# A change to a kernel

A Trainium2 kernel in Tile. Each change is traced through the code before it is run; then its result is given, and at the end why.

## The inputs

From the reference program:

~~~python
D_MODEL = 1024
BATCH = 1
SEQ = 2048
DEPTH = 1
D_SSM = D_MODEL
SSM_HEAD_DIM = 64
SSM_HEADS = D_SSM // SSM_HEAD_DIM
SSM_GROUPS = 2
SSM_STATE = 128
CONV_WIDTH = 5
CHUNK = 128
D_XBC = D_SSM + 2 * SSM_GROUPS * SSM_STATE
ATTN_HEAD_DIM = 64
ATTN_HEADS = D_MODEL // ATTN_HEAD_DIM
ATTN_KV_HEADS = 4
D_ATTN = ATTN_HEADS * ATTN_HEAD_DIM
D_KV = ATTN_KV_HEADS * ATTN_HEAD_DIM
WINDOW = 128
BLOCK = 128
D_MIX = D_SSM + D_ATTN
D_FF = 4 * D_MODEL
EPS = 1e-6
IN_SIZES = (D_SSM, D_XBC, 2 * SSM_HEADS, D_ATTN, D_KV, D_KV)
D_IN = sum(IN_SIZES)
IN_OFFSETS = tuple(int(o) for o in np.cumsum(IN_SIZES)[:-1])
kernel_name = "hybrid_ssd_swa_encoder_layer"
_drawn_inputs = setup_inputs
def setup_inputs(seed: int = 0) -> dict:
    key = jax.random.key(seed)
    ks = jax.random.split(key, 18)
    f32 = jnp.float32
    nrm = lambda k, shape, scale: jax.random.normal(k, shape, f32) * scale
    gain = lambda k, shape: 1.0 + 0.05 * jax.random.normal(k, shape, f32)
    dt0 = jnp.exp(jax.random.uniform(ks[5], (DEPTH, 2, SSM_HEADS), f32,
                                     jnp.log(1e-3), jnp.log(1e-1)))
    dt_bias = dt0 + jnp.log(-jnp.expm1(-dt0))
    a_log = jnp.log(jax.random.uniform(ks[6], (DEPTH, 2, SSM_HEADS), f32, 1.0, 16.0))
    return {
        "x": nrm(ks[0], (BATCH, SEQ, D_MODEL), 1.0),
        "norm_mix_pre": gain(ks[1], (DEPTH, D_MODEL)),
        "w_in": nrm(ks[2], (DEPTH, D_MODEL, D_IN), D_MODEL ** -0.5),
        "conv_w": nrm(ks[3], (DEPTH, CONV_WIDTH, D_XBC), CONV_WIDTH ** -0.5),
        "conv_b": nrm(ks[4], (DEPTH, D_XBC), 0.01),
        "dt_bias": dt_bias,
        "a_log": a_log,
        "d_skip": gain(ks[7], (DEPTH, SSM_HEADS)),
        "ssm_norm": gain(ks[8], (DEPTH, D_SSM)),
        "attn_sink": nrm(ks[9], (DEPTH, ATTN_HEADS), 0.5),
        "w_out": nrm(ks[10], (DEPTH, D_MIX, D_MODEL), D_MIX ** -0.5),
        "norm_mix_post": gain(ks[11], (DEPTH, D_MODEL)),
        "norm_mlp_pre": gain(ks[12], (DEPTH, D_MODEL)),
        "w_up": nrm(ks[13], (DEPTH, D_MODEL, D_FF), D_MODEL ** -0.5),
        "w_down": nrm(ks[14], (DEPTH, D_FF, D_MODEL), D_FF ** -0.5),
        "norm_mlp_post": gain(ks[15], (DEPTH, D_MODEL)),
    }
def setup_inputs(seed=0):
    import zlib
    import numpy as np
    out = dict(_drawn_inputs(seed))
    spreads = {}
    factors = {'conv_b': 4.877, 'd_skip': 3.48, 'attn_sink': 8.0}
    for name, (base, spread) in spreads.items():
        noise = np.random.default_rng([zlib.crc32(name.encode()), seed]).standard_normal(out[name].shape)
        drawn = base * np.exp(spread * noise) if base else spread * noise
        out[name] = __import__('jax').numpy.asarray(drawn.astype(out[name].dtype))
    for name, factor in factors.items():
        out[name] = (out[name] * factor).astype(out[name].dtype)
    return out
~~~

## The kernel

This version passes the check below. Parts that the changes do not touch are left out, as marked.

~~~python
from contextlib import ExitStack
import numpy as np
import concourse.bass as bass
import concourse.tile as tile
from concourse import mybir
F32 = mybir.dt.float32
F32R = mybir.dt.float32r
AF = mybir.ActivationFunctionType
ALU = mybir.AluOpType
PSUM = bass.MemoryType.PSUM
DRAM = bass.MemoryType.DRAM
P = 128
D = 1024
T = 2048
TH = 1024
TB = 512
H = 16
NCH = T // P
EPS = 1e-6
# ... lines 20 to 25 stand in the diff
        self.ctx, self.tc, self.nc, self.a, self.out = ctx, tc, tc.nc, a, out
# ... lines 27 to 35 stand in the diff
        self.d_k = d("dk", [2, 256, T])
        self.d_v = d("dv", [NCH, P, 512])
        self.d_z = d("dz", [8, P, T])
        self.d_xh = d("dxh", [12, P, 130])
        self.d_x = d("dx", [NCH, P, D])
        self.d_bt = d("dbt", [NCH, P, 256])
        self.d_bc = d("dbc", [4, P, T])
        self.d_sm = d("dsm", [NCH, P, 288])
        self.d_pb = d("dpb", [NCH, P, D])
# ... lines 45 to 99 stand in the diff
        return w
    def gemm(self, srcs, acts, evict):
        nc = self.nc
        ws = [self.wchunk(s) for s in srcs]
        nk = 4 * len(ws)
        for b in range(len(acts[0])):
            ps = self.pg.tile([P, TB], F32, tag="g", name="psg")
            for k in range(nk):
                w, s = ws[k // 4], acts[k][b]
                nc.tensor.matmul(ps, w[:, 0, k % 4], s[:, 0], start=k == 0, stop=False)
# ... lines 110 to 157 stand in the diff
        for kc in range(2):
            raw = pool.tile([P, 4, 288], F32, tag="cv", name="dtvr", bufs=6)
            nc.sync.dma_start(raw, a["w_dtv"][kc])
            hi = pool.tile([P, 4, 288], F32R, tag="cv", name="dtvh", bufs=6)
            lo = pool.tile([P, 4, 288], F32R, tag="cv", name="dtvl", bufs=6)
            self.split(hi, lo, raw)
            whi.append(hi)
            wlo.append(lo)
        sm = lambda n: pool.tile([P, 8, 32], F32, tag=n, name=n, bufs=1)
        raw = sm("dtraw")
# ... lines 168 to 178 left out
            v = pool.tile([P, 4, 2, 64], F32R, tag="st", name="vst")
# ... lines 180 to 202 left out
        for c0 in (0, 4):
# ... lines 204 to 221 left out
    def proj_k(self, pool, hf, h):
        nc, a = self.nc, self.a
        for j in range(2):
            def ev(ps, b):
                t0 = hf * TH + b * TB
                hi = pool.tile([P, TB], F32R, tag="st", name="khi")
                lo = pool.tile([P, TB], F32R, tag="st", name="klo")
                self.split(hi, lo, ps)
                nc.sync.dma_start(self.d_k[0, j * P:(j + 1) * P, t0:t0 + TB], hi.bitcast(F32))
                nc.sync.dma_start(self.d_k[1, j * P:(j + 1) * P, t0:t0 + TB], lo.bitcast(F32))
            self.gemm([a["w_in"][28 + j, kc] for kc in range(2)], h, ev)
            yield
    def proj_q(self, pool, hf, h):
        nc, a = self.nc, self.a
        for j in range(8):
            def ev(ps, b):
                t0 = hf * TH + b * TB
                hi = pool.tile([P, TB], F32R, tag="st", name="qhi")
                lo = pool.tile([P, TB], F32R, tag="st", name="qlo")
                sc = self.qs[:, j:j + 1]
                nc.scalar.activation(hi, ps, AF.Copy, scale=sc)
                nc.vector.scalar_tensor_tensor(lo, ps, sc, hi.bitcast(F32), ALU.mult, ALU.subtract)
                nc.sync.dma_start(self.d_q[0, j * P:(j + 1) * P, t0:t0 + TB], hi.bitcast(F32))
# ... lines 245 to 256 stand in the diff
            yield
    def proj_xbc(self, pool, hf, h):
        nc, a = self.nc, self.a
        for j in range(12):
            raw = pool.tile([P, 1156], F32, tag="cv", name="craw", bufs=6)
            if hf:
                n, s0, c0, nch = 896, 126, 9, 7
                nc.vector.memset(raw[:, 1024:1026], 0.0)
            else:
                n, s0, c0, nch = 1152, 0, 0, 9
# ... lines 267 to 287 left out
                    st = pool.tile([P, TB], F32, tag="st", name="xst")
# ... lines 289 to 294 left out
            yield
    def carry_step(self, carry, ps, g, td, first):
        nc = self.nc
        c = carry[:, g * 512:(g + 1) * 512]
        if first:
            nc.vector.tensor_copy(c, ps)
            return
        cv = c.rearrange("p (h d) -> p h d", d=64)
        nc.gpsimd.tensor_mul(cv, cv, td[:, g * 8:(g + 1) * 8, None].broadcast_to([P, 8, 64]))
# ... lines 304 to 310 stand in the diff
    def ssd_back(self, pool):
        nc = self.nc
        carry = pool.tile([P, D], F32, tag="carry", name="carry_b", bufs=1)
        for c in range(NCH - 1, 0, -1):
            X = pool.tile([P, D], F32, tag="X", name="Xb")
            nc.sync.dma_start(X, self.d_x[c])
            bt = pool.tile([P, 256], F32, tag="bt", name="btb")
            nc.sync.dma_start(bt, self.d_bt[c])
            sm = pool.tile([P, 288], F32, tag="sm", name="smb")
            nc.sync.dma_start(sm, self.d_sm[c])
            for g in range(2):
                xw = self.wx(pool, X, sm[:, 48:64], g)
                ps = self.ps("psb")
                nc.tensor.matmul(ps, bt[:, g * P:(g + 1) * P], xw, start=True, stop=True)
# ... lines 325 to 395 stand in the diff
                nc.gpsimd.tensor_mul(v3(y), v3(X[:, gs]), hb(self.dsk))
                nc.vector.tensor_add(y, y, pdiag)
                for ok, state, o in ((c > 0, carry, 0), (c < NCH - 1, None, 16)):
                    if not ok:
                        continue
                    po = self.ps("pso")
# ... lines 402 to 408 stand in the diff
                    nc.tensor.matmul(ps, bt[:, g * P:(g + 1) * P], xw, start=True, stop=True)
                    self.carry_step(carry, ps, g, sm[:, 64:80], c == 0)
                yield
                sz = pool.tile([P, 4, P], F32, tag="sz", name="sz")
                nc.sync.dma_start(sz, self.d_z[4 * g:4 * g + 4, :, c * P:(c + 1) * P].rearrange("j p t -> p j t"))
                pt = self.ps("pst")
                for i in range(4):
# ... lines 416 to 421 stand in the diff
        for n in blocks:
            kb0, kb1 = max(n - 1, 0), min(n + 1, NCH - 1) + 1
            nk = kb1 - kb0
            W = nk * P
            bias = self.bias[:, (kb0 - n + 1) * P:(kb0 - n + 1) * P + W]
            for g in range(4):
                kt = []
# ... lines 429 to 442 left out
                for r in range(4):
# ... lines 444 to 451 left out
                    p4.append(p)
                hs = slice(g * 4, g * 4 + 4)
                nc.vector.tensor_mul(m[:, 0], m[:, 0], self.hc[:, 0, hs])
                nc.vector.tensor_add(m[:, 1], m[:, 0], self.sink[:, hs])
                nc.scalar.activation(m[:, 1], m[:, 1], AF.Exp)
                for r in range(4):
                    hd = g * 4 + r
                    nc.scalar.activation(p4[r][:, :W], p4[r][:, :W], AF.Exp, bias=m[:, 0, r:r + 1],
                                         scale=float(np.float32(SLOPES[hd])), accum_out=m[:, 2, r:r + 1])
# ... lines 461 to 467 stand in the diff
                    pt = self.ps("pspt")
                    for r in range(4):
                        nc.tensor.transpose(pt[:, r * P:(r + 1) * P], p4[r][:, kb * P:(kb + 1) * P], self.ident)
                    hl = pool.tile([P, 2, TB], F32R, tag="pt", name="pt")
# ... lines 472 to 478 stand in the diff
                for rr in range(2):
                    nc.sync.dma_start(
# ... lines 481 to 546 stand in the diff
                    nc.vector.tensor_sub(s[:, 1], t, s[:, 0].bitcast(F32))
                    sl.append(s)
# ... lines 549 to 628 stand in the diff
    tri = np.stack([s <= l, s >= l, s > l, s < l], 1).astype(f)
    mask = np.stack([np.where(s <= l, 0, NEG), np.where(s >= l, 0, NEG)], 1).astype(f)
    q, k = np.arange(P)[:, None], np.arange(3 * P)[None, :]
    dist = np.abs(k - P - q)
    bias = np.where(dist <= P, -dist, NEG).astype(f)
    p = np.arange(P)
    row = np.zeros((P, 19), f)
    row[:, 0] = np.where(p % 32 >= 16, -1, 0)
    row[:, 1] = (p % 64 < 32)
    row[:, 2] = (p % 64 >= 32)
    row[:, 3:] = (p[:, None] % 16) == np.arange(16)[None, :]
    sl = np.array(SLOPES, f)
    qs = np.zeros((P, 8), f)
    for j in range(8):
# ... lines 643 to 650 stand in the diff
def _arrays(x, norm_mix_pre, w_in, conv_w, conv_b, dt_bias, a_log, d_skip, ssm_norm,
            attn_sink, w_out, norm_mix_post, norm_mlp_pre, w_up, w_down, norm_mlp_post):
# ... lines 653 to 675 stand in the diff
         for n, v in arrays.items()}
    out = nc.dram_tensor("out_dram", (8, P, T), F32, kind="ExternalOutput").ap()
    with tile.TileContext(nc) as tc:
        layer(tc, a, out)
def kernel(**inputs):
    import concourse.bacc as _bacc
    from concourse.bass_utils import run_bass_kernel_spmd as _run
# ... lines 683 to 688 left out
~~~

## The check

Each version is built for the chip and then run in the instruction-level simulator with its race detector on. The run must end, and the outputs must be finite and agree with the reference within bounds. A version can fail by a data race, a semaphore race, a deadlock, NaN or inf, wrong values, a read of memory that it has not written, or a refusal by the build. The simulator fills memory that was never written with NaN and refuses most reads of bytes that still belong to an earlier tile. Tile gives a tile its slot at its first write; tiles of one tag take their slots in the order in which the code first writes them, while other ready work may be reordered; a deadlock over slots is found when the kernel is built.

## Change 1, to the kernel above

~~~diff
--- before.py
+++ after.py
@@ -20,6 +20,9 @@
 NEG = -1e30
 LN_SCALE = 2.0 ** -44
 LN_BIAS = -22.0 * float(np.log(2.0))
+VECS = ("norm_mix_pre", "ssm_norm", "norm_mix_post", "norm_mlp_pre", "norm_mlp_post")
+PACK = (("ident", 128), ("tri", 512), ("bias", 384), ("row", 19), ("qs", 8), ("head", 32), ("conv_w", 60), ("conv_b", 12))
+NPACK = sum(w for _, w in PACK)
 SLOPES = [2.0 ** (-8.0 * (h + 1) / H) for h in range(H)]
 class Layer:
     def __init__(self, ctx, tc, a, out):
@@ -27,9 +30,10 @@
         nc = self.nc
         self.cp = ctx.enter_context(tc.tile_pool(name="const", bufs=1))
         self.wp = ctx.enter_context(tc.tile_pool(name="wts", bufs=1))
-        self.ap_ = ctx.enter_context(tc.tile_pool(name="act", bufs=21))
-        self.pg = ctx.enter_context(tc.tile_pool(name="psg", bufs=3, space=PSUM))
-        self.psd = ctx.enter_context(tc.tile_pool(name="pss", bufs=5, space=PSUM))
+        self.ap_ = ctx.enter_context(tc.tile_pool(name="act", bufs=16))
+        self.tp = ctx.enter_context(tc.tile_pool(name="tmp", bufs=3))
+        self.pg = ctx.enter_context(tc.tile_pool(name="psg", bufs=2, space=PSUM))
+        self.psd = ctx.enter_context(tc.tile_pool(name="pss", bufs=6, space=PSUM))
         dp = ctx.enter_context(tc.tile_pool(name="scr", bufs=1, space=DRAM))
         d = lambda n, s: dp.tile(s, F32, tag=n, name=n)
         self.d_q = d("dq", [2, D, T])
@@ -45,55 +49,65 @@
         self.d_g = d("dg", [8, P, T])
         self.d_y = d("dy", [8, P, T])
         self.d_x2 = d("dx2", [8, P, T])
-        self.consts()
-    def consts(self):
-        nc, a = self.nc, self.a
-        def c(name, shape, src=None):
-            t = self.cp.tile(shape, F32, tag=name, name=name)
-            nc.sync.dma_start(t, a[name] if src is None else src)
-            return t
-        def r(name, src):
-            t = self.cp.tile(list(src.shape), F32R, tag=name, name=name)
-            nc.vector.tensor_copy(t, src)
-            return t
-        self.vec = {n: c(n, [P, 8]) for n in
-                    ("norm_mix_pre", "ssm_norm", "norm_mix_post", "norm_mlp_pre", "norm_mlp_post")}
+        self.d_h = d("dh", [8, P, 2, 2, TB])
+        self.d_mix = d("dmix", [8, P, T])
+        self.d_rr = d("drr", [P, T])
+        self.d_xs = d("dxs", [P, T])
+        self.d_gs = d("dgs", [P, T])
+    def consts_first(self):
+        nc, a = self.nc, self.a
+        v = self.cp.tile([P, 5, 8], F32, tag="vec", name="vec")
+        nc.sync.dma_start(v, a["c_vec"])
+        self.vec = {n: v[:, i] for i, n in enumerate(VECS)}
         self.eps = self.cp.tile([P, 2], F32, tag="eps", name="eps")
         nc.vector.memset(self.eps[:, 0:1], EPS * LN_SCALE)
         nc.vector.memset(self.eps[:, 1:2], LN_BIAS)
         self.ones = self.cp.tile([P, P], F32, tag="ones", name="ones")
         nc.vector.memset(self.ones, 1.0)
-        self.ident = c("c_ident", [P, P])
-        tri = c("c_tri", [P, 4, P])
+    def consts(self):
+        nc, a = self.nc, self.a
+        pk = self.cp.tile([P, NPACK], F32, tag="pack", name="pack")
+        nc.sync.dma_start(pk, a["c_pack"])
+        o = 0
+        v = {}
+        for n, w in PACK:
+            v[n] = pk[:, o:o + w]
+            o += w
+        self.ident = v["ident"]
+        tri = v["tri"].rearrange("p (a l) -> p a l", a=4)
         self.LE, self.GE, self.GT, self.LT = (tri[:, i] for i in range(4))
-        msk = self.wp.tile([P, 4, P], F32, tag="wr", name="msk", bufs=3)[:, :2]
+        self.bias, self.rowc, self.qs = v["bias"], v["row"], v["qs"]
+        self.hc = v["head"].rearrange("p (a h) -> p a h", a=2)
+        self.cw = v["conv_w"].rearrange("p (j k) -> p j k", k=5)
+        self.cb = v["conv_b"]
+        msk = self.wp.tile([P, 4, P], F32, tag="wr", name="msk", bufs=2)[:, :2]
         nc.sync.dma_start(msk, a["c_mask"])
-        self.identr = r("identr", self.ident)
-        self.maskr = r("maskr", msk)
-        self.bias = c("c_bias", [P, 384])
-        self.rowc = c("c_row", [P, 19])
-        self.qs = c("c_qs", [P, 8])
-        self.hc = c("c_head", [P, 2, H])
-        self.cw = c("conv_w", [P, 12, 5])
-        self.cb = c("conv_b", [P, 12])
-        bc = lambda n, w: c(n, [P, w], a[n].broadcast_to([P, w]))
-        self.dtb = bc("dt_bias", 32)
-        self.A = bc("a_log", 32)
-        self.dsk = bc("d_skip", H)
-        self.sink = bc("attn_sink", H)
+        self.identr = self.cp.tile([P, P], F32R, tag="identr", name="identr")
+        nc.vector.tensor_copy(self.identr, self.ident)
+        self.maskr = self.cp.tile([P, 2, P], F32R, tag="maskr", name="maskr")
+        nc.vector.tensor_copy(self.maskr, msk)
+        hp = self.cp.tile([P, 96], F32, tag="hp", name="hp")
+        nc.sync.dma_start(hp, a["c_hp"].broadcast_to([P, 96]))
+        self.dtb, self.A, self.dsk, self.sink = hp[:, 0:32], hp[:, 32:64], hp[:, 64:80], hp[:, 80:96]
         nc.scalar.activation(self.A, self.A, AF.Exp)
         nc.vector.tensor_scalar(self.A, self.A, -1.0, None, ALU.mult)
         self.sinks = self.cp.tile([P, H], F32, tag="sinks", name="sinks")
         nc.vector.tensor_mul(self.sinks, self.sink, self.hc[:, 1])
     def ps(self, name="pss"):
         return self.psd.tile([P, TB], F32, tag="s", name=name)
+    def ld(self, name):
+        return self.tp.tile([P, TB], F32, tag="ld", name=name)
+    def gld(self, src):
+        t = self.tp.tile([P, TB], F32, tag="gl", name="gld")
+        self.nc.sync.dma_start(t, src)
+        return t
     def slot(self, name="slot"):
         return self.ap_.tile([P, 2, TB], F32R, tag="a", name=name)
     def split(self, hi, lo, src):
         self.nc.scalar.copy(hi, src)
         self.nc.vector.tensor_sub(lo, src, hi.bitcast(F32))
     def wchunk(self, src):
-        raw = self.wp.tile([P, 4, P], F32, tag="wr", name="wr", bufs=3)
+        raw = self.wp.tile([P, 4, P], F32, tag="wr", name="wr", bufs=2)
         self.nc.sync.dma_start(raw, src)
         w = self.wp.tile([P, 2, 4, P], F32R, tag="ws", name="ws", bufs=4)
         self.split(w[:, 0], w[:, 1], raw)
@@ -110,48 +124,66 @@
                 nc.tensor.matmul(ps, w[:, 0, k % 4], s[:, 1], start=False, stop=False)
                 nc.tensor.matmul(ps, w[:, 1, k % 4], s[:, 0], start=False, stop=k == nk - 1)
             evict(ps, b)
-    def sumsq(self, pool, srcs):
+    def sqacc(self, srcs):
         nc = self.nc
         acc = None
         for s in srcs:
-            t = pool.tile([P, TB], F32, tag="nt", name="sq")
+            t = self.tp.tile([P, TB], F32, tag="nt", bufs=4, name="sq")
             nc.scalar.activation(t, s, AF.Square)
             if acc is None:
                 acc = t
             else:
                 nc.vector.tensor_add(acc, acc, t)
+        return acc
+    def sumsq(self, srcs):
+        return self.bsum(self.sqacc(srcs))
+    def bsum(self, acc):
         ps = self.ps("ssq")
-        nc.tensor.matmul(ps, self.ones, acc, start=True, stop=True)
+        self.nc.tensor.matmul(ps, self.ones, acc, start=True, stop=True)
         return ps
-    def rsqrt(self, pool, v):
-        nc = self.nc
-        y = pool.tile([P, TB], F32, tag="nt", name="rs_y")
+    def rsqrt(self, v):
+        nc = self.nc
+        y = self.tp.tile([P, TB], F32, tag="nt", bufs=4, name="rs_y")
         nc.scalar.activation(y, v, AF.Ln, scale=LN_SCALE)
         nc.scalar.activation(y, y, AF.Exp, bias=self.eps[:, 1:2], scale=-0.5)
-        t = pool.tile([P, TB], F32, tag="nt", name="rs_t")
+        t = self.tp.tile([P, TB], F32, tag="nt", bufs=4, name="rs_t")
         nc.vector.scalar_tensor_tensor(t, v, -0.5, y, ALU.mult, ALU.mult)
         nc.vector.tensor_mul(t, t, y)
         nc.vector.scalar_tensor_tensor(y, t, 1.5, y, ALU.add, ALU.mult)
         return y
-    def rnorm(self, pool, srcs):
-        v = pool.tile([P, TB], F32, tag="nt", name="rn_v")
-        self.nc.vector.tensor_scalar(v, self.sumsq(pool, srcs), 1.0 / D, EPS, ALU.mult, ALU.add)
-        return self.rsqrt(pool, v)
-    def load_h(self, pool, hf, h):
+    def rnorm(self, srcs):
+        return self.rnorm_ps(self.sumsq(srcs))
+    def rnorm_of(self, acc):
+        return self.rnorm_ps(self.bsum(acc))
+    def rnorm_ps(self, ps):
+        v = self.tp.tile([P, TB], F32, tag="nt", bufs=4, name="rn_v")
+        self.nc.vector.tensor_scalar(v, ps, 1.0 / D, EPS, ALU.mult, ALU.add)
+        return self.rsqrt(v)
+    def load_h(self, pool, hf, h, first=False):
         nc, a = self.nc, self.a
         for b in range(2):
             t0 = hf * TH + b * TB
-            def load(kt):
-                x = pool.tile([P, TB], F32, tag="xin", name="xin", bufs=4)
+            xs = []
+            for kt in range(8):
+                x = pool.tile([P, TB], F32, tag="xin", name="xin", bufs=8)
                 nc.sync.dma_start(x, a["xT"][kt, :, t0:t0 + TB])
-                return x
-            r = self.rnorm(pool, map(load, range(8)))
+                xs.append(x)
+            if first and b == 0:
+                self.consts_first()
+            r = self.rnorm(xs)
             for kt in range(8):
-                x = load(kt)
+                x = xs[kt]
                 nc.vector.scalar_tensor_tensor(x, x, self.vec["norm_mix_pre"][:, kt:kt + 1], r, ALU.mult, ALU.mult)
                 s = self.slot("h")
                 self.split(s[:, 0], s[:, 1], x)
                 h[kt][b] = s
+                if hf:
+                    nc.sync.dma_start(self.d_h[kt, :, b], s.bitcast(F32))
+    def reload_h(self, h):
+        for b in range(2):
+            for kt in range(8):
+                h[kt][b] = s = self.slot("hr")
+                self.nc.sync.dma_start(s.bitcast(F32), self.d_h[kt, :, b])
     def dtv(self, pool, hf, h):
         nc, a = self.nc, self.a
         whi, wlo = [], []
@@ -245,12 +277,12 @@
                 nc.sync.dma_start(self.d_q[1, j * P:(j + 1) * P, t0:t0 + TB], lo.bitcast(F32))
             self.gemm([a["w_in"][20 + j, kc] for kc in range(2)], h, ev)
             yield
-    def proj_z(self, pool, hf, h):
+    def proj_z(self, hf, h):
         nc, a = self.nc, self.a
         for j in range(8):
             def ev(ps, b):
                 t0 = hf * TH + b * TB
-                z = pool.tile([P, TB], F32, tag="st", name="z")
+                z = self.ld("z")
                 nc.scalar.activation(z, ps, AF.Silu)
                 nc.sync.dma_start(self.d_z[j, :, t0:t0 + TB], z)
             self.gemm([a["w_in"][j, kc] for kc in range(2)], h, ev)
@@ -304,7 +336,7 @@
         nc.vector.tensor_add(c, c, ps)
     def wx(self, pool, X, ws, g):
         nc = self.nc
-        xw = pool.tile([P, 8, 64], F32, tag="xw", name="xw", bufs=2)
+        xw = pool.tile([P, 8, 64], F32, tag="xw", name="xw", bufs=1)
         nc.gpsimd.tensor_mul(xw, X[:, g * 512:(g + 1) * 512].rearrange("p (h d) -> p h d", d=64),
                              ws[:, g * 8:(g + 1) * 8, None].broadcast_to([P, 8, 64]))
         return xw.rearrange("p h d -> p (h d)")
@@ -325,71 +357,78 @@
                 self.carry_step(carry, ps, g, sm[:, 80:96], c == NCH - 1)
             nc.sync.dma_start(self.d_pb[c - 1], carry)
             yield
-    def ssd_fwd(self, pool, c0, c1, st):
-        nc = self.nc
-        if c0 == 0:
-            st["carry"] = pool.tile([P, D], F32, tag="carry", name="carry_f", bufs=1)
-        carry = st["carry"]
+    def ssd_prep(self, pool, c):
+        nc = self.nc
         rc = self.rowc
         delta = rc[:, 3:19]
-        for c in range(c0, c1):
-            X = pool.tile([P, D], F32, tag="X", name="X")
-            nc.sync.dma_start(X, self.d_x[c])
-            bt = pool.tile([P, 256], F32, tag="bt", name="bt")
-            nc.sync.dma_start(bt, self.d_bt[c])
-            sm = pool.tile([P, 288], F32, tag="sm", name="sm")
-            nc.sync.dma_start(sm, self.d_sm[c])
-            bc = pool.tile([P, 4, P], F32, tag="bc", name="bc")
-            nc.sync.dma_start(bc, self.d_bc[:, :, c * P:(c + 1) * P].rearrange("j p t -> p j t"))
+        X = pool.tile([P, D], F32, tag="X", name="X")
+        nc.sync.dma_start(X, self.d_x[c])
+        sm = pool.tile([P, 288], F32, tag="sm", name="sm")
+        nc.sync.dma_start(sm, self.d_sm[c])
+        bc = pool.tile([P, 4, P], F32, tag="bc", name="bc")
+        nc.sync.dma_start(bc, self.d_bc[:, :, c * P:(c + 1) * P].rearrange("j p t -> p j t"))
+        bt = pool.tile([P, 256], F32, tag="bt", name="bt")
+        nc.sync.dma_start(bt, self.d_bt[c])
+        pr = self.ps("psr")[:, :P]
+        for o, tri in ((0, self.LE), (64, self.GE)):
+            nc.tensor.matmul(pr[o:o + 32], sm[:, 96 + o:128 + o], tri, start=True, stop=False)
+            nc.tensor.matmul(pr[o:o + 32], sm[:, 224 + o // 2:256 + o // 2], self.ident, start=False, stop=True)
+            nc.tensor.matmul(pr[o + 32:o + 64], sm[:, 128 + o:160 + o], tri, start=True, stop=True)
+        hi = pool.tile([P, P], F32R, tag="r1", name="rhi", bufs=1)
+        nc.scalar.copy(hi, pr)
+        sp = pool.tile([P, P], F32R, tag="r2", name="rsp", bufs=1)
+        nc.vector.scalar_tensor_tensor(sp, hi.bitcast(F32), rc[:, 0:1], pr, ALU.mult, ALU.add)
+        spf = sp.bitcast(F32)
+        lhs = pool.tile([P, P], F32R, tag="r3", name="rlhs", bufs=2)
+        nc.vector.tensor_scalar(lhs, spf, rc[:, 1:2], rc[:, 2:3], ALU.mult, ALU.add)
+        tr = pool.tile([P, P], F32, tag="r4", name="rtr", bufs=1)
+        nc.vector.tensor_scalar(tr, spf, rc[:, 2:3], rc[:, 1:2], ALU.mult, ALU.add)
+        rhs = []
+        for g in range(2):
+            t = pool.tile([P, 8, P], F32R, tag="rhs", name="rrhs", bufs=3)
+            nc.gpsimd.tensor_mul(t, tr[:, None, :].broadcast_to([P, 8, P]),
+                                 delta[:, 8 * g:8 * g + 8, None].broadcast_to([P, 8, P]))
+            rhs.append(t.rearrange("p h l -> p (h l)"))
+        pc = self.ps("pscb")
+        for g in range(2):
+            nc.tensor.matmul(pc[:, g * P:(g + 1) * P], bc[:, g], bc[:, 2 + g], start=True, stop=True)
+        cb = pool.tile([P, 2, P], F32, tag="cb", name="cb", bufs=2)
+        nc.scalar.copy(cb, pc[:, :256].rearrange("p (g l) -> p g l", g=2))
+        return X, sm, bc, bt, lhs, rhs, cb
+    def ssd_fwd(self, pool):
+        nc = self.nc
+        carry = pool.tile([P, D], F32, tag="carry", name="carry_f", bufs=1)
+        nxt = self.ssd_prep(pool, 0)
+        for c in range(NCH):
+            X, sm, bc, bt, lhs, rhs, cb = nxt
             if c < NCH - 1:
                 pb = pool.tile([P, D], F32, tag="pb", name="pb", bufs=1)
                 nc.sync.dma_start(pb, self.d_pb[c])
-            pr = self.ps("psr")[:, :P]
-            for o, tri in ((0, self.LE), (64, self.GE)):
-                nc.tensor.matmul(pr[o:o + 32], sm[:, 96 + o:128 + o], tri, start=True, stop=False)
-                nc.tensor.matmul(pr[o:o + 32], sm[:, 224 + o // 2:256 + o // 2], self.ident, start=False, stop=True)
-                nc.tensor.matmul(pr[o + 32:o + 64], sm[:, 128 + o:160 + o], tri, start=True, stop=True)
-            hi = pool.tile([P, P], F32R, tag="r1", name="rhi", bufs=1)
-            nc.scalar.copy(hi, pr)
-            sp = pool.tile([P, P], F32R, tag="r2", name="rsp", bufs=1)
-            nc.vector.scalar_tensor_tensor(sp, hi.bitcast(F32), rc[:, 0:1], pr, ALU.mult, ALU.add)
-            spf = sp.bitcast(F32)
-            lhs = pool.tile([P, P], F32R, tag="r3", name="rlhs", bufs=1)
-            nc.vector.tensor_scalar(lhs, spf, rc[:, 1:2], rc[:, 2:3], ALU.mult, ALU.add)
-            tr = pool.tile([P, P], F32, tag="r4", name="rtr", bufs=1)
-            nc.vector.tensor_scalar(tr, spf, rc[:, 2:3], rc[:, 1:2], ALU.mult, ALU.add)
-            rhs = pool.tile([P, H, P], F32R, tag="rhs", name="rrhs", bufs=1)
-            nc.gpsimd.tensor_mul(rhs, tr[:, None, :].broadcast_to([P, H, P]),
-                                 delta[:, :, None].broadcast_to([P, H, P]))
-            rhs = rhs.rearrange("p h l -> p (h l)")
-            pc = self.ps("pscb")
-            for g in range(2):
-                nc.tensor.matmul(pc[:, g * P:(g + 1) * P], bc[:, g], bc[:, 2 + g], start=True, stop=True)
-            cb = pool.tile([P, 2, P], F32, tag="cb", name="cb", bufs=1)
-            nc.scalar.copy(cb, pc[:, :256].rearrange("p (g l) -> p g l", g=2))
-            yield
+            gsum = None
             for g in range(2):
                 gs = slice(g * 512, (g + 1) * 512)
                 pdiag = self.ps("psy")
-                for q in (2 * g, 2 * g + 1):
+                for q in range(2):
                     E = []
                     for d in range(2):
                         pu = self.ps("psu")
-                        nc.tensor.matmul(pu, lhs[64 * d:64 * d + 64], rhs[64 * d:64 * d + 64, q * TB:(q + 1) * TB],
+                        nc.tensor.matmul(pu, lhs[64 * d:64 * d + 64], rhs[g][64 * d:64 * d + 64, q * TB:(q + 1) * TB],
                                          start=True, stop=False)
                         nc.tensor.matmul(pu, self.identr, self.maskr[:, d:d + 1].broadcast_to([P, 4, P]),
                                          start=False, stop=True)
-                        e = pool.tile([P, TB], F32, tag="E", name="E", bufs=4)
+                        e = pool.tile([P, TB], F32, tag="E", name="E", bufs=3)
                         nc.scalar.activation(e, pu, AF.Exp)
                         E.append(e)
-                    nc.gpsimd.tensor_add(E[0], E[0], E[1])
+                    nc.vector.tensor_add(E[0], E[0], E[1])
                     Ev = E[0].rearrange("p (h l) -> p h l", l=P)
                     nc.vector.tensor_mul(Ev, Ev, cb[:, g:g + 1].broadcast_to([P, 4, P]))
                     for i in range(4):
-                        h = q * 4 + i
+                        h = g * 8 + q * 4 + i
                         nc.tensor.matmul(pdiag[:, (h % 8) * 64:(h % 8 + 1) * 64], E[0][:, i * P:(i + 1) * P],
                                          X[:, h * 64:(h + 1) * 64], start=True, stop=True)
                     yield
+                if g == 0 and c < NCH - 1:
+                    nxt = self.ssd_prep(pool, c + 1)
                 hb = lambda x: x[:, g * 8:(g + 1) * 8, None].broadcast_to([P, 8, 64])
                 v3 = lambda x: x.rearrange("p (h d) -> p h d", d=64)
                 y = pool.tile([P, 512], F32, tag="y", name="y")
@@ -402,7 +441,7 @@
                     nc.tensor.matmul(po, bc[:, 2 + g], (carry if o == 0 else pb)[:, gs], start=True, stop=True)
                     t = pool.tile([P, 512], F32, tag="yt", name="yt")
                     nc.vector.tensor_mul(v3(t), v3(po), hb(sm[:, o:o + 16]))
-                    nc.gpsimd.tensor_add(y, y, t)
+                    nc.vector.tensor_add(y, y, t)
                 if c < NCH - 1:
                     xw = self.wx(pool, X, sm[:, 32:48], g)
                     ps = self.ps("psf")
@@ -416,6 +455,14 @@
                     nc.tensor.transpose(pt[:, i * P:(i + 1) * P], y[:, i * P:(i + 1) * P], self.ident)
                 nc.vector.tensor_mul(sz, sz, pt.rearrange("p (j t) -> p j t", j=4))
                 nc.sync.dma_start(self.d_g[4 * g:4 * g + 4, :, c * P:(c + 1) * P].rearrange("j p t -> p j t"), sz)
+                sq = pool.tile([P, 4, P], F32, tag="yt", name="gsq")
+                nc.scalar.activation(sq, sz, AF.Square)
+                s = pool.tile([P, P], F32, tag="gsum", name="gsum")
+                nc.vector.reduce_sum(s, sq.rearrange("p j t -> p t j"), axis=mybir.AxisListType.X)
+                if g:
+                    nc.vector.tensor_add(s, s, gsum)
+                    nc.sync.dma_start(self.d_gs[:, c * P:(c + 1) * P], s)
+                gsum = s
                 yield
     def attention(self, pool, blocks):
         nc = self.nc
@@ -461,7 +508,7 @@
                 nc.vector.tensor_add(m[:, 3], m[:, 1], m[:, 2])
                 nc.vector.reciprocal(m[:, 3], m[:, 3])
                 for r in range(4):
-                    nc.gpsimd.tensor_scalar(p4[r][:, :W], p4[r][:, :W], m[:, 3, r:r + 1], 1.0, ALU.mult, ALU.mult)
+                    nc.vector.tensor_scalar(p4[r][:, :W], p4[r][:, :W], m[:, 3, r:r + 1], None, ALU.mult)
                 yield
                 po = self.ps("psav")
                 for kb in range(nk):
@@ -472,7 +519,7 @@
                     self.split(hl[:, 0], hl[:, 1], pt)
                     for s in range(2):
                         nc.tensor.matmul(po, v[:, kb], hl[:, s], start=kb == 0 and s == 0, stop=kb == nk - 1 and s == 1)
-                o = pool.tile([64, 4, P], F32, tag="o", name="o")
+                o = pool.tile([64, 4, P], F32, tag="o", name="o", bufs=1)
                 of = o.rearrange("p r t -> p (r t)")
                 nc.scalar.copy(of, po[64:128])
                 nc.vector.tensor_add(of, of, po[0:64])
@@ -481,66 +528,80 @@
                         self.d_y[2 * g + rr, :, n * P:(n + 1) * P].rearrange("(r d) t -> d r t", d=64),
                         o[:, 2 * rr:2 * rr + 2])
                 yield
-    def tail(self, pool, hf):
-        nc, a = self.nc, self.a
-        t0 = hf * TH
-        tok = lambda b: slice(t0 + b * TB, t0 + (b + 1) * TB)
-        fa = lambda n: [pool.tile([P, 2, TB], F32, tag="f", name=n, bufs=8) for _ in range(8)]
-        act = [[None, None] for _ in range(8)]
+    def load(self, src, name):
+        t = self.ld(name)
+        self.nc.sync.dma_start(t, src)
+        return t
+    def wo_attn_prep(self, b):
+        nc = self.nc
+        act = []
         for kt in range(8):
-            for b in range(2):
-                y = pool.tile([P, TB], F32, tag="ld", name="yld", bufs=3)
-                nc.sync.dma_start(y, self.d_y[kt, :, tok(b)])
-                act[kt][b] = s = self.slot("ya")
-                self.split(s[:, 0], s[:, 1], y)
-        mix = fa("mix")
+            y = self.gld(self.d_y[kt, :, b * TB:(b + 1) * TB])
+            s = self.slot("ya")
+            self.split(s[:, 0], s[:, 1], y)
+            act.append([s])
+        return act
+    def wo_attn(self, b, act):
+        nc, a = self.nc, self.a
         for j in range(8):
-            self.gemm([a["w_out"][j, 2 + kc] for kc in range(2)], act,
-                      lambda ps, b: nc.scalar.copy(mix[j][:, b], ps))
+            def ev(ps, _):
+                t = self.ld("mev")
+                nc.scalar.copy(t, ps)
+                nc.scalar.dma_start(self.d_mix[j, :, b * TB:(b + 1) * TB], t)
+            self.gemm([a["w_out"][j, 2 + kc] for kc in range(2)], act, ev)
             yield
-        act = [[None, None] for _ in range(8)]
+    def wo_ssm_prep(self, b):
+        nc = self.nc
+        tok = slice(b * TB, (b + 1) * TB)
+        r = self.rnorm_ps(self.bsum(self.gld(self.d_gs[:, tok])))
+        act = []
+        for kt in range(8):
+            g = self.gld(self.d_g[kt, :, tok])
+            nc.vector.scalar_tensor_tensor(g, g, self.vec["ssm_norm"][:, kt:kt + 1], r, ALU.mult, ALU.mult)
+            s = self.slot("ga")
+            self.split(s[:, 0], s[:, 1], g)
+            act.append([s])
+        return act
+    def wo_ssm(self, b, act, pool, mix):
+        nc, a = self.nc, self.a
+        for j in range(8):
+            def ev(ps, _):
+                t = pool.tile([P, TB], F32, tag="mix", name="mix")
+                nc.sync.dma_start(t, self.d_mix[j, :, b * TB:(b + 1) * TB])
+                nc.vector.tensor_add(t, t, ps)
+                mix.append(t)
+            self.gemm([a["w_out"][j, kc] for kc in range(2)], act, ev)
+            yield
+    def post(self, b, mix):
+        nc = self.nc
+        tok = slice(b * TB, (b + 1) * TB)
+        r = self.rnorm(mix)
+        for j in range(8):
+            x = self.load(self.a["xT"][j, :, tok], "xld")
+            m = mix[j]
+            nc.vector.scalar_tensor_tensor(m, m, self.vec["norm_mix_post"][:, j:j + 1], r, ALU.mult, ALU.mult)
+            nc.vector.tensor_add(m, m, x)
+            nc.sync.dma_start(self.d_x2[j, :, tok], m)
+        nc.sync.dma_start(self.d_xs[:, tok], self.sqacc(mix))
+    def tok(self, hf, b):
+        return slice(hf * TH + b * TB, hf * TH + (b + 1) * TB)
+    def mlp(self, pool, hf, facc):
+        nc, a = self.nc, self.a
+        h2 = [[None, None] for _ in range(8)]
         for b in range(2):
-            def load(kt):
-                g = pool.tile([P, TB], F32, tag="ld", name="gld", bufs=3)
-                nc.sync.dma_start(g, self.d_g[kt, :, tok(b)])
-                return g
-            r = self.rnorm(pool, map(load, range(8)))
-            for kt in range(8):
-                g = load(kt)
-                nc.vector.scalar_tensor_tensor(g, g, self.vec["ssm_norm"][:, kt:kt + 1], r, ALU.mult, ALU.mult)
-                act[kt][b] = s = self.slot("ga")
-                self.split(s[:, 0], s[:, 1], g)
-        for j in range(8):
-            self.gemm([a["w_out"][j, kc] for kc in range(2)], act,
-                      lambda ps, b: nc.vector.tensor_add(mix[j][:, b], mix[j][:, b], ps))
-            yield
-        h2 = [[None, None] for _ in range(8)]
-        r2 = []
-        for b in range(2):
-            r = self.rnorm(pool, [mix[j][:, b] for j in range(8)])
             for j in range(8):
-                x = pool.tile([P, TB], F32, tag="ld", name="xld", bufs=3)
-                nc.sync.dma_start(x, a["xT"][j, :, tok(b)])
-                m = mix[j][:, b]
-                nc.vector.scalar_tensor_tensor(m, m, self.vec["norm_mix_post"][:, j:j + 1], r, ALU.mult, ALU.mult)
-                nc.vector.tensor_add(m, m, x)
-                nc.sync.dma_start(self.d_x2[j, :, tok(b)], m)
+                m = self.gld(self.d_x2[j, :, self.tok(hf, b)])
                 h2[j][b] = s = self.slot("h2")
                 w = self.vec["norm_mlp_pre"][:, j:j + 1]
                 nc.scalar.activation(s[:, 0], m, AF.Copy, scale=w)
                 nc.vector.scalar_tensor_tensor(s[:, 1], m, w, s[:, 0].bitcast(F32), ALU.mult, ALU.subtract)
-            rr = pool.tile([P, TB], F32, tag="r2", name="r2", bufs=2)
-            y = self.rnorm(pool, [mix[j][:, b] for j in range(8)])
-            nc.vector.tensor_mul(rr, y, y)
-            r2.append(rr)
-        facc = fa("facc")
         for qt in range(4):
             ff = []
             for i in range(8):
                 sl = []
                 def up(ps, b):
-                    s = self.slot("ff") if 2 * i + b < 5 else pool.tile([P, 2, TB], F32R, tag="ff", name="ff", bufs=11)
-                    t = pool.tile([P, TB], F32, tag="ld", name="relu", bufs=3)
+                    s = pool.tile([P, 2, TB], F32R, tag="ff", name="ff", bufs=16)
+                    t = self.ld("relu")
                     nc.scalar.activation(t, ps, AF.Relu)
                     nc.scalar.activation(s[:, 0], t, AF.Square)
                     nc.vector.tensor_mul(t, t, t)
@@ -549,80 +610,127 @@
                 self.gemm([a["w_up"][qt * 8 + i, kc] for kc in range(2)], h2, up)
                 ff.append(sl)
                 yield
-            for j in range(8):
-                def down(ps, b):
-                    f = facc[j][:, b]
-                    if qt == 0:
-                        nc.scalar.copy(f, ps)
-                    else:
-                        nc.vector.tensor_add(f, f, ps)
-                self.gemm([a["w_down"][j, 2 * qt + kc] for kc in range(2)], ff, down)
-                yield
-        for b in range(2):
-            ps = self.sumsq(pool, [facc[j][:, b] for j in range(8)])
-            v = pool.tile([P, TB], F32, tag="nt", name="fv")
-            nc.vector.tensor_mul(v, r2[b], r2[b])
-            nc.vector.tensor_mul(v, v, ps)
-            nc.vector.tensor_scalar(v, v, 1.0 / D, EPS, ALU.mult, ALU.add)
-            r = self.rsqrt(pool, v)
-            nc.vector.tensor_mul(r, r, r2[b])
-            for j in range(8):
-                x = pool.tile([P, TB], F32, tag="ld", name="x2ld", bufs=3)
-                nc.sync.dma_start(x, self.d_x2[j, :, tok(b)])
-                f = facc[j][:, b]
-                nc.vector.scalar_tensor_tensor(f, f, self.vec["norm_mlp_post"][:, j:j + 1], r, ALU.mult, ALU.mult)
-                nc.vector.tensor_add(f, f, x)
-                nc.sync.dma_start(self.out[j, :, tok(b)], f)
-        yield
-def weave(main, sides, ratio=1):
-    import itertools
-    side = itertools.chain(*sides)
-    acc = 0.0
-    for _ in main:
-        acc += ratio
-        while acc >= 1:
-            acc -= 1
-            next(side, None)
-    return side
+            for bs in (((0,), (1,)) if hf and qt == 3 else ((0, 1),)):
+                for j in range(8):
+                    def down(ps, i):
+                        f = facc[j][:, bs[i]]
+                        if qt == 0:
+                            nc.scalar.copy(f, ps)
+                        else:
+                            nc.vector.tensor_add(f, f, ps)
+                    self.gemm([a["w_down"][j, 2 * qt + kc] for kc in range(2)], [[f[b] for b in bs] for f in ff], down)
+                    yield
+                if qt == 1:
+                    for b in range(2):
+                        y = self.rnorm_ps(self.bsum(self.load(self.d_xs[:, self.tok(hf, b)], "xsld")))
+                        nc.vector.tensor_mul(y, y, y)
+                        nc.sync.dma_start(self.d_rr[:, self.tok(hf, b)], y)
+                if qt == 3:
+                    for b in bs:
+                        self.final(hf, b, facc)
+    def final(self, hf, b, facc):
+        nc = self.nc
+        tok = self.tok(hf, b)
+        ps = self.sumsq([facc[j][:, b] for j in range(8)])
+        rr = self.load(self.d_rr[:, tok], "rr")
+        v = self.tp.tile([P, TB], F32, tag="nt", name="fv", bufs=4)
+        nc.vector.tensor_mul(v, rr, rr)
+        nc.vector.tensor_mul(v, v, ps)
+        nc.vector.tensor_scalar(v, v, 1.0 / D, EPS, ALU.mult, ALU.add)
+        r = self.rsqrt(v)
+        nc.vector.tensor_mul(r, r, rr)
+        for j in range(8):
+            x = self.load(self.d_x2[j, :, tok], "x2ld")
+            f = facc[j][:, b]
+            nc.vector.scalar_tensor_tensor(f, f, self.vec["norm_mlp_post"][:, j:j + 1], r, ALU.mult, ALU.mult)
+            nc.vector.tensor_add(f, f, x)
+            nc.sync.dma_start(self.out[j, :, tok], f)
+def take(it, n):
+    for _ in range(n):
+        if next(it, it) is it:
+            return
 def run_all(it):
     for _ in it:
         pass
+def weave(tc, main, side, n_main, n_side, boost):
+    done = 0
+    for i, _ in enumerate(main):
+        want = n_side * (i + 1) // n_main
+        with tc.high_priority(offset=boost):
+            take(side, want - done)
+        done = want
+    with tc.high_priority(offset=boost):
+        take(side, n_side - done)
 def chain(*gs):
     for g in gs:
         yield from g
-def layer(tc, a, out):
+def both(a, na, b, nb):
+    i = j = 0
+    while i < na or j < nb:
+        if i * nb <= j * na and i < na:
+            next(a, None)
+            i += 1
+        else:
+            next(b, None)
+            j += 1
+        yield
+def layer(tc, a, out, boost=2000):
     with ExitStack() as ctx:
         L = Layer(ctx, tc, a, out)
-        att_ctx = ExitStack()
-        ph = lambda: [[None, None] for _ in range(8)]
-        pool = lambda st, n, side, bufs=2: st.enter_context(tc.tile_pool(name=n, bufs=bufs, side=side, reuse_waits="tile"))
-        patt = pool(att_ctx, "att", "right")
-        p1 = ExitStack()
-        pp = pool(p1, "p1", "left", 4)
-        att = None
-        for hf in (1, 0):
-            h = ph()
-            L.load_h(pp, hf, h)
-            main = chain(L.dtv(pp, hf, h), L.proj_k(pp, hf, h), L.proj_xbc(pp, hf, h), L.proj_q(pp, hf, h), L.proj_z(pp, hf, h))
-            if hf == 1:
-                run_all(main)
+        nc = tc.nc
+        nc.scalar.preload_act_table_set("natural_log_exp_and_others")
+        def pool(n, side, bufs=2):
+            st = ExitStack()
+            return st.enter_context(tc.tile_pool(name=n, bufs=bufs, side=side, reuse_waits="tile")), st
+        slots = lambda: [[None, None] for _ in range(8)]
+        pa, sa = pool("att", "right")
+        pp, s1 = pool("p1", "left", 4)
+        h = slots()
+        L.load_h(pp, 1, h, True)
+        L.consts()
+        att = L.attention(pa, range(NCH - 1, -1, -1))
+        run_all(chain(L.dtv(pp, 1, h), L.proj_k(pp, 1, h), L.proj_xbc(pp, 1, h), L.proj_q(pp, 1, h)))
+        h = slots()
+        L.load_h(pp, 0, h)
+        weave(tc, chain(L.dtv(pp, 0, h), L.proj_xbc(pp, 0, h), L.proj_k(pp, 0, h), L.proj_q(pp, 0, h)),
+              att, 27, 56, boost)
+        s1.close()
+        sp, s2 = pool("ssd", "left")
+        back, fwd = L.ssd_back(sp), L.ssd_fwd(sp)
+        weave(tc, L.proj_z(0, h), both(back, 15, att, 24), 8, 39, boost)
+        h = slots()
+        L.reload_h(h)
+        weave(tc, L.proj_z(1, h), both(fwd, 32, att, 24), 8, 56, boost)
+        w3, w2 = L.wo_attn_prep(3), L.wo_attn_prep(2)
+        weave(tc, chain(L.wo_attn(3, w3), L.wo_attn(2, w2)), both(fwd, 32, att, 24), 16, 56, boost)
+        run_all(att)
+        sa.close()
+        pm, s3 = pool("mix", "right", 16)
+        w0, w1 = L.wo_attn_prep(0), L.wo_attn_prep(1)
+        weave(tc, chain(L.wo_attn(0, w0), L.wo_attn(1, w1)), fwd, 16, 32, boost)
+        act = L.wo_ssm_prep(0)
+        for b in range(4):
+            mix = []
+            m = L.wo_ssm(b, act, pm, mix)
+            if b < 2:
+                weave(tc, m, fwd, 8, 16, boost)
             else:
-                att = L.attention(patt, range(15, -1, -1))
-                import itertools
-                weave(main, [itertools.islice(att, 56)], 56 / 36)
-        p1.close()
-        s_ctx = ExitStack()
-        sp = pool(s_ctx, "ssd", "left")
-        st = {}
-        weave(chain(L.ssd_back(sp), L.ssd_fwd(sp, 0, 16, st)), [att], 72 / (15 + 16 * 9))
-        run_all(att)
-        s_ctx.close()
-        att_ctx.close()
-        t_ctx = ExitStack()
-        tp = pool(t_ctx, "tail", "left", 4)
+                run_all(m)
+            if b == 1:
+                run_all(fwd)
+                s2.close()
+                nc.scalar.preload_act_table_set("natural_log_exp_and_others")
+            if b < 3:
+                act = L.wo_ssm_prep(b + 1)
+            L.post(b, mix)
+        s3.close()
+        pt, s5 = pool("mlp", "left")
+        pf, s4 = pool("f", "left", 8)
+        fa = lambda n: [pf.tile([P, 2, TB], F32, tag="f", name=n) for _ in range(8)]
         for hf in (0, 1):
-            run_all(L.tail(tp, hf))
-        t_ctx.close()
+            run_all(L.mlp(pt, hf, fa("facc")))
+        s4.close()
+        s5.close()
 def _consts():
     f = np.float32
     s, l = np.arange(P)[:, None], np.arange(P)[None, :]
@@ -643,8 +751,8 @@
         qs[:64, j] = f(0.125) / sl[2 * j]
         qs[64:, j] = f(0.125) / sl[2 * j + 1]
     head = np.broadcast_to(np.stack([-sl, f(1) / sl])[None], (P, 2, H))
-    return {"c_ident": np.eye(P, dtype=f), "c_tri": tri, "c_mask": mask, "c_bias": bias,
-            "c_row": row, "c_qs": qs, "c_head": head}
+    return {"ident": np.eye(P, dtype=f), "tri": tri, "mask": mask, "bias": bias,
+            "row": row, "qs": qs, "head": head}
 def _tiles(w):
     K, N = w.shape
     return w.reshape(K // 512, 4, P, N // P, P).transpose(3, 0, 2, 1, 4)
@@ -653,23 +761,22 @@
     vec = lambda v: np.asarray(v)[0].reshape(8, P).T
     w = np.asarray(w_in)[0]
     z, xbc, dt, q, k, v = np.split(w, [1024, 2560, 2592, 3616, 3872], axis=1)
+    c = _consts()
+    c["conv_w"] = np.asarray(conv_w)[0].reshape(5, 12, P).transpose(2, 1, 0)
+    c["conv_b"] = np.asarray(conv_b)[0].reshape(12, P).T
+    one = lambda v: np.asarray(v)[0].reshape(1, -1)
     d = {
         "xT": np.asarray(x)[0].T.reshape(8, P, T),
         "w_in": _tiles(np.concatenate([z, xbc, q, k], 1)),
         "w_dtv": np.concatenate([v, dt], 1).reshape(2, 4, P, 288).transpose(0, 2, 1, 3),
-        "conv_w": np.asarray(conv_w)[0].reshape(5, 12, P).transpose(2, 1, 0),
-        "conv_b": np.asarray(conv_b)[0].reshape(12, P).T,
-        "dt_bias": np.asarray(dt_bias)[0].reshape(1, 32),
-        "a_log": np.asarray(a_log)[0].reshape(1, 32),
-        "d_skip": np.asarray(d_skip)[0].reshape(1, H),
-        "attn_sink": np.asarray(attn_sink)[0].reshape(1, H),
         "w_out": _tiles(np.asarray(w_out)[0]),
         "w_up": _tiles(np.asarray(w_up)[0]),
         "w_down": _tiles(np.asarray(w_down)[0]),
-        "norm_mix_pre": vec(norm_mix_pre), "ssm_norm": vec(ssm_norm), "norm_mix_post": vec(norm_mix_post),
-        "norm_mlp_pre": vec(norm_mlp_pre), "norm_mlp_post": vec(norm_mlp_post),
+        "c_vec": np.stack([vec(v) for v in (norm_mix_pre, ssm_norm, norm_mix_post, norm_mlp_pre, norm_mlp_post)], 1),
+        "c_pack": np.concatenate([c[n].reshape(P, w) for n, w in PACK], 1),
+        "c_mask": c["mask"],
+        "c_hp": np.concatenate([one(dt_bias), one(a_log), one(d_skip), one(attn_sink)], 1),
     }
-    d.update(_consts())
     return {n: np.ascontiguousarray(v) for n, v in d.items()}
 def build(nc, arrays):
     a = {n: nc.dram_tensor(n + "_dram", v.shape, mybir.dt.from_np(v.dtype), kind="ExternalInput").ap()
~~~

### Trace

1. Hunks in order.
 - Globals `VECS`, `PACK`, `NPACK`.
 - Pools: `act` 21 to 16 slots, new `tmp`, PSUM 2 + 6 banks.
 - DRAM scratch `d_h`, `d_mix`, `d_rr`, `d_xs`, `d_gs`.
 - Constants packed into `vec`, `pack`, `hp`; `wr` 3 to 2 slots.
 - Norm helpers move to `tmp` tag `nt` (4 slots); `load_h` keeps eight `xin` and stores `d_h`.
 - `proj_z` uses tag `ld`; `xw` has one slot.
 - `ssd_fwd` splits off `ssd_prep`; `rhs` becomes [P,8,P] with 3 slots; some gpsimd operations go to vector; `gsum` feeds `d_gs`.
 - `tail` becomes `wo_attn`, `wo_ssm`, `post`, `mlp`, `final`.
 - `layer` has a new weave; the host arrays are packed.

2. Constants. Widths are 128+512+384+19+8+32+60+12 = 1155. The host concatenates `c[n].reshape(P, w) for n, w in PACK`: tri (128,4,128) gives 512, head (128,2,16) gives 32, conv_w (128,12,5) gives 60, matching `"p (j k) -> p j k", k=5`. `c_hp` is 32+32+16+16 = 96, cut at 0, 32, 64, 80. `c_vec` stacks five (128,8) on axis 1, in the order of `VECS`. Is anything read before it is traced? `load_h(pp, 1, h, True)` calls `consts_first()` before its first `rnorm`, so `ones`, `eps` and `vec` exist; `L.consts()` comes before `dtv`. Names and offsets agree.

3. PSUM. 2 + 6 is eight banks. `pdiag` now stays live across `ssd_prep(pool, c + 1)`, which takes `psr` and `pscb`; both are drained inside prep by `scalar.copy`, the `sp` operation and the `cb` copy. `pdiag` is drained by `tensor_add(y, y, pdiag)` after at most those two. Attention steps interleave only at yields, and none falls between prep and that add. Before it, at the q yields, `pdiag` may be open while attention holds its own banks; in code order `psav` is opened and drained without a yield. The printed holders fit six slots. The scores lines 444 to 451 are left out.

4. `ssd_prep` slots. c=0: rhs g0 in A, g1 in B. In c=0, g=0 after both q trips, prep(1) takes C, then A, whose last readers (the g0 `pu` matmuls) are already traced. c=1 has C and A; prep(2), after C was read, takes B (c=0 g1, finished) then C. The cycle repeats through prep(15); at c=15 `c < NCH - 1` skips prep. X, sm, bc, bt, lhs and cb have two slots for two live chunks. E with 3: q0 takes two, q1 takes the third and then one whose add or pdiag matmuls are earlier in code. `yt` holds `t` or `gsq`, each consumed at once. `gsum`: g0's tile is read by g1's add; two slots suffice. No tile waits for a reader traced later.

5. Is `h = g * 8 + q * 4 + i` the old index? Formerly q ran over 2g, 2g+1 with h = 4q+i: g=1 gave 8..15. Now 8+0..7, the same. `rhs[g]` columns q*512 to q*512+511 hold heads 8g+4q to 8g+4q+3. Values are kept.

6. `d_gs`. `sq` is [P,4,P]; `reduce_sum` over "p t j" sums j on the free axis, giving [P,128]. g=1 adds `gsum` and stores. `bsum` with `ones` sums partitions, so 128 × 4 × 2 = 1024 channels, then 1/D and EPS. This equals the old `rnorm` of g.

7. Producers before consumers in weave. `ssd_fwd` yields 4 per g, 8 per chunk, 128 in all: 32+32+32+16+16 = 128. `wo_ssm_prep(0)` comes after 96 (chunks 0..11) and needs 0..3; prep(1) after 112 needs 4..7; prep(2) after `run_all(fwd)`. Attention yields two per printed group, eight per block: 56+24+24+24 = 128. After 104, blocks 15..3 are done; `wo_attn_prep(3)` and `(2)` need 15..8. During the first 56, blocks 15..9 read keys from block 8 up, all from hf=1. If `dtv` (yields unseen) made main 28 long, `want` would be 58 and `range(-2)` would be empty; block 8 would start only after the hf=0 keys were traced. `ssd_back` has 15 yields, all taken, so `d_pb` is complete before fwd. `d_z` hf=0 precedes chunks 0..3 of fwd, and hf=1 precedes chunk 8. `d_mix` order 3, 2, 0, 1 all precedes `wo_ssm(0)`.

8. `act` slots, 16. `h` hf=1 fills 16; the hf=0 load reuses them after the hf=1 projections. `proj_z(0)` reads that h, then `reload_h` refills from `d_h`, written only `if hf`. Its shape `[8, P, 2, 2, TB]` at `[kt, :, b]` is [P,2,TB], that of the slot. The bytes are already split hi and lo, so the bitcast reload preserves them. Then 8+8 for `w3`, `w2`; 8+8 for `w0`, `w1`; 8 per `wo_ssm_prep`; h2 16 per half. Every reuse follows the last reader.

9. `tmp`. `nt` with 4: `final` holds v, y, t; `post` holds r while `sqacc` runs after its last use. `wo_ssm_prep` keeps r over eight trips with no other `nt`. `ld` with 3: `rr` is held through `rsqrt`, with no `ld` between. `gl` is consumed per trip. `mix` has 16 for 8 per block. No cycle.

10. Space. Constants with 32-byte padding: 160+32+512+4640+512+1024+384+64 = 7328. wts 4096+16384 = 20480; act 65536; tmp 20480. Base 113824. ssd: 4096+8192+2048+2304+4096+2560+12288+2048+4096+6144+4096+4096+2048+4096+1024 = 63232. With mix 32768: 209824. MLP: 113824+65536+32768 = 212128. The Trainium skill's SBUF page gives 224 KiB less 16 KiB of scratch, about 208 KiB. Both fit, the second by about 700 bytes. In the att phases the base falls by about 2 KiB, `o` by 2 KiB, ssd grows by 2560, and p1 exchanges `nt` for four `xin`; the sums do not grow.

11. MLP. Host order: `ff[i]` is `[b0, b1]`; `[[f[b] for b in bs] for f in ff]` gives 8 × len(bs), and `facc[j][:, bs[i]]` picks the matching half. For hf=1, qt=3, b=0 finishes, `final` runs, then b=1. `ff` has 16 slots for 16 tiles per qt, all read by the downs before the next qt. `facc` has 8 slots; hf=1 rewrites them at qt=0 after hf=0's `final`. `d_rr` holds y·y as the old `r2` did, and `d_xs` is written in `post` after the residual add.

12. Legality. `vector.tensor_scalar(..., None, ALU.mult)` is a form already used on `self.A`. No gpsimd operation gains a PSUM operand, and `tensor_add(t, t, ps)` has one PSUM input, as the PSUM page requires. DMA touches only SBUF and DRAM. Tile orders the DRAM tiles and the tile releases, boosted priority included. `preload_act_table_set` is a builder call whose body is not printed.

13. Weighing: no certain fault was found. The riskiest new access is the `d_gs` read in `wo_ssm_prep`, closed by `nc.sync.dma_start(self.d_gs[:, c * P:(c + 1) * P], s)` traced well before it. The residual risk is the margin of about 700 bytes and unseen scheduling. The forecast is a pass.

Verdict before the run: it passes the check (chance of passing: 79 in 100).

### Result

The version passed the check.

## Why change 1 passed

A near version deadlocked:

~~~text
DeadlockException: Deadlock detected!
Tile h2_21551 (needed by I-21552, InstActivation from kernel.py::596) is waiting for a slot of tag 'a' of pool 'act' (bufs=16); all of that tag's slots are held by h2_16987, h2_16992, h2_16997, h2_17002, h2_17007, h2_17012, h2_17017, h2_17022, h2_17027, h2_17032, h2_17037, h2_17042, h2_17047, h2_17052, h2_17057, h2_17062.
Tile gld_21564 (needed by I-21565, InstDMACopy from kernel.py::102) is waiting for a slot of tag 'gl' of pool 'tmp' (bufs=3); all of that tag's slots are held by gld_21549, gld_21554, gld_21559.
[cut]
~~~

From that version to this one:

~~~diff
--- before.py
+++ after.py
@@ -81,5 +81,5 @@
         self.cw = v["conv_w"].rearrange("p (j k) -> p j k", k=5)
         self.cb = v["conv_b"]
-        msk = self.wp.tile([P, 4, P], F32, tag="wr", name="msk", bufs=3)[:, :2]
+        msk = self.wp.tile([P, 4, P], F32, tag="wr", name="msk", bufs=2)[:, :2]
         nc.sync.dma_start(msk, a["c_mask"])
         self.identr = self.cp.tile([P, P], F32R, tag="identr", name="identr")
@@ -108,5 +108,5 @@
         self.nc.vector.tensor_sub(lo, src, hi.bitcast(F32))
     def wchunk(self, src):
-        raw = self.wp.tile([P, 4, P], F32, tag="wr", name="wr", bufs=3)
+        raw = self.wp.tile([P, 4, P], F32, tag="wr", name="wr", bufs=2)
         self.nc.sync.dma_start(raw, src)
         w = self.wp.tile([P, 2, 4, P], F32R, tag="ws", name="ws", bufs=4)
@@ -601,5 +601,5 @@
                 sl = []
                 def up(ps, b):
-                    s = pool.tile([P, 2, TB], F32R, tag="ff", name="ff", bufs=15)
+                    s = pool.tile([P, 2, TB], F32R, tag="ff", name="ff", bufs=16)
                     t = self.ld("relu")
                     nc.scalar.activation(t, ps, AF.Relu)
@@ -706,5 +706,5 @@
         run_all(att)
         sa.close()
-        pm, s3 = pool("mix", "right", 12)
+        pm, s3 = pool("mix", "right", 16)
         w0, w1 = L.wo_attn_prep(0), L.wo_attn_prep(1)
         weave(tc, chain(L.wo_attn(0, w0), L.wo_attn(1, w1)), fwd, 16, 32, boost)
~~~

The tightest place is tag `ff` in `mlp`. Each `qt` makes 8 × 2 = 16 tiles of `ff`. `self.gemm(..., [[f[b] for b in bs] for f in ff], down)` sums over all eight `ff` tiles of one `b`, for every `j`, so no tile is released before the `j` loop's last use of it. The 16th tile, `i` = 7 and `b` = 1, is read by every `b` = 1 pass. The line `tag="ff", name="ff", bufs=16` gives it a slot.

With `bufs=15` the 16th tile waits on 15 tiles. The seven held for `b` = 1 need the 16th itself, and the eight for `b` = 0 are freed only after eight passes, the later of which come behind the blocked `b` = 1 pass. The up projections of the next `qt` then never run, so the `h2` tiles of the first half are never released. The message shows that end: `h2_21551` waits on 16 held `h2` tiles and `gld_21564` on three `gld`. The `ff` wait itself is likely in the cut part.

The former kernel had 5 `slot("ff")` plus 11 pool slots, also 16. The rule, that slots must cover all tiles live until a common reader, comes from the code's readers and the message's slot waits.

On a chip. No chip run of this version is shown, and a pass in the simulator leaves that open.

The trace in hindsight. Step 11 decided it: "`ff` has 16 slots for 16 tiles per qt, all read by the downs before the next qt". The recounts agree: 1155 packed columns, 63232 bytes for ssd, 212128 for the MLP phase with about 700 to spare, 128 yields of `fwd`, at least 104 attention steps giving blocks 15..3. Step 13 named `d_gs` as the riskiest access, while the near run shows the slot count of `ff` was the exact fit. The result settles the space doubt and the build doubt over `preload_act_table_set`. Step 3 for the score tiles and step 7 for the yields of `dtv` and attention rested partly on left-out lines.

To carry over. When tiles kept in two places are merged into one tag, count those that must be live together until their common reader, here 8 × 2 `ff` tiles per `qt`, and compare with `bufs`; one slot fewer deadlocks the build.
